# Transformer block with convolution, compressed attention, gated embedding, layer norms and MLP

A Trainium2 kernel in Tile, and a series of changes to it. Each change is traced through the code, then its result is given.

The kernel runs one block on 256 tokens of width 2048, held as two row tiles of 128. Most weights stream from DRAM through the Sync queue into staging tiles such as `raw`. ScalarE and VectorE split them into a high and a low part, and TensorE sums three partial products in PSUM, through `wstat` and `xstat` or as seven block products in the class `Seven`. Generators such as `side` are advanced between weight chunks, so that transposes, sums and evacuations are written among the matmuls. Tile orders readers and writers of each tile, and `after(ins)` adds compile-time order edges on one engine; PSUM tiles share eight one-slot tags `b0` to `b7`.

## The inputs

The reference program's inputs, by name, type and shape:

~~~text
x: float32 [1, 256, 2048]
p: float32 [1, 1, 256, 256]
w_in: float32 [1, 2048, 15408]
conv_w: float32 [1, 3, 2048]
cmp_pe_k: float32 [1, 32, 128]
cmp_w1_k: float32 [1, 4096, 256]
cmp_w2_k: float32 [1, 256, 128]
cmp_pe_v: float32 [1, 32, 128]
cmp_w1_v: float32 [1, 4096, 256]
cmp_w2_v: float32 [1, 256, 128]
w_conv_out: float32 [1, 2048, 2048]
w_attn_out: float32 [1, 2048, 2048]
w_mix_out: float32 [1, 2048, 2048]
ln1_g: float32 [1, 2048]
ln1_b: float32 [1, 2048]
w_mlp_up: float32 [1, 2048, 8192]
w_mlp_down: float32 [1, 8192, 2048]
w_ple: float32 [1, 256, 2048]
w_ple_gate: float32 [1, 2048, 2048]
ln2_g: float32 [1, 2048]
ln2_b: float32 [1, 2048]
rel_bias: float32 [32, 16]
~~~

## The kernel

This version passes the check below. Parts that the changes do not touch are left out, as marked.

~~~python
from contextlib import ExitStack, nullcontext
import numpy as np
import concourse.bass as bass
import concourse.tile as tile
from concourse import mybir
from concourse._compat import with_exitstack
from concourse.masks import make_identity
F32 = mybir.dt.float32
F32R = mybir.dt.float32r
AF = mybir.ActivationFunctionType
ALU = mybir.AluOpType
AX = mybir.AxisListType
P = 128
T = 256
NT = T // P
D = 2048
KT = D // P
DFF = 4 * D
NH, NKV, HD = 16, 4, 128
CMP_LEN, CMP_STRIDE = 32, 16
NCMP = (T - CMP_LEN) // CMP_STRIDE + 1
HID = 2 * HD
NB = 32
PLE = 256
LN_EPS = 1e-5
NEG = -1e30
ALPHA = 2.0 ** 0.25
SCALE = HD ** -0.5
GELU_C = 0.7978845608028654
LOG_STARTS = (16, 23, 32, 46, 64, 91, 128, 182)
C_BG, C_CG, C_HX, C_Q = 0, D, 2 * D, 3 * D
C_KC, C_VC, C_KS, C_VS, C_KW, C_VW = (4 * D + 512 * i for i in range(6))
C_NG = 4 * D + 512 * 6
C_MA = C_NG + 3 * NH
C_MB = C_MA + D
@with_exitstack
def block_kernel(ctx: ExitStack, tc: tile.TileContext, x, p, w_in, conv_w, cmp_pe_k, cmp_w1_k, cmp_w2_k,
# ... lines 38 to 44 left out
    const = ctx.enter_context(tc.tile_pool(name="const", bufs=1))
    big = ctx.enter_context(tc.tile_pool(name="big", bufs=1))
    wp = ctx.enter_context(tc.tile_pool(name="wp", bufs=1))
    dram = ctx.enter_context(tc.tile_pool(name="dram", bufs=1, space=bass.MemoryType.DRAM))
    psum = ctx.enter_context(tc.tile_pool(name="psum", bufs=1, space=bass.MemoryType.PSUM))
    def f32(ap):
        return ap.bitcast(F32)
    def after(ins):
        return tc.issue_after(ins) if ins is not None else nullcontext()
    def split(src, hi, lo):
        last_hi[0] = nc.scalar.activation(hi, src, AF.Copy).ins
        last_lo[0] = nc.vector.tensor_sub(lo, src, f32(hi)).ins
        return last_lo[0]
    last_hi, last_lo, last_whi, last_wlo, last_raw = [None], [None], [None], [None], [None]
    def on_rows(src):
        return src.rearrange("(k p) n -> p k n", p=P)
    def wchunk(src, nk, n, behind=None):
        raw = wp.tile([P, nk, n], F32, tag="raw", name="raw", bufs=4)
        last_raw[0] = nc.sync.dma_start(raw, src).ins
        hi = wp.tile([P, nk, n], F32R, tag="whi", name="whi", bufs=4)
        lo = wp.tile([P, nk, n], F32R, tag="wlo", name="wlo", bufs=3)
        low, high = behind if isinstance(behind, tuple) else (behind, None)
        with after(high):
            last_whi[0] = nc.scalar.activation(hi, raw, AF.Copy).ins
        with after(low):
            last_wlo[0] = nc.vector.tensor_sub(lo, raw, f32(hi)).ins
        return hi, lo
    def wstat(src, c0, mov, evac, r0=0, nk=4, ahead=None, behind=None, ps=None):
        apart = ps is not None
        if not apart:
            ps = [mm([P, 2, T]) for _ in range(2)]
        for k0 in range(0, KT, nk):
            hi, lo = wchunk(on_rows(src[r0 + k0 * P:r0 + (k0 + nk) * P, c0:c0 + 256]), nk, 256,
                            behind(k0 // nk) if behind is not None else None)
            if ahead is not None:
                for kk in range(nk):
                    ahead(k0 + kk)
            def high(kk, f):
                last_mm[0] = nc.tensor.matmul(
                    ps[f].rearrange("p a t -> p (a t)"), hi[:, kk, f * P:(f + 1) * P],
                    mov[:, k0 + kk].rearrange("p a t -> p (a t)"), start=(k0 + kk == 0),
                    stop=(k0 + kk == KT - 1), skip_group_check=True).ins
            def low(kk, f):
                last_mm[0] = nc.tensor.matmul(ps[f][:, 1, :], lo[:, kk, f * P:(f + 1) * P],
                                              mov[:, k0 + kk, 0, :], start=False, stop=False,
                                              skip_group_check=True).ins
            last = k0 + nk == KT
            parts_ = (low, high) if last and ahead is None or ahead is None and k0 // nk % 2 == 1 else (high, low)
            if apart:
                order = [(part, kk, f) for part in parts_ for f in range(2) for kk in range(nk)]
                if last:
                    order.sort(key=lambda o: o[2])
            else:
                order = [(part, kk, f) for part in parts_ for kk in range(nk) for f in range(2)]
            for part, kk, f in order:
                part(kk, f)
            yield
        for f in range(2 if evac is not None else 0):
            evac(f, ps[f][:, 0, :], ps[f][:, 1, :])
    def xstat(src, c0, n, sta, evac, r0=0, nkt=KT, ahead=None, behind=None, ps=None, kt0=0, begun=(False, False)):
        if ps is None:
            ps = [mm([P, n]) for _ in range(NT)]
        for k2 in range(nkt // 2):
            hi, lo = wchunk(on_rows(src[r0 + k2 * 256:r0 + (k2 + 1) * 256, c0:c0 + n]), 2, n,
                            behind(k2) if behind is not None else None)
            for kk in range(2):
                kt = 2 * k2 + kk
                if ahead is not None:
                    ahead(kt)
                for t in range(NT):
                    ts = slice(t * P, (t + 1) * P)
                    nc.tensor.matmul(ps[t], sta[:, kt0 + kt, 0, ts], hi[:, kk, :],
                                     start=(kt == 0 and not begun[t]), stop=False, skip_group_check=begun[t])
                    nc.tensor.matmul(ps[t], sta[:, kt0 + kt, 1, ts], hi[:, kk, :], start=False, stop=False,
                                     skip_group_check=begun[t])
                for t in range(NT):
                    ts = slice(t * P, (t + 1) * P)
                    last_mm[0] = nc.tensor.matmul(ps[t], sta[:, kt0 + kt, 0, ts], lo[:, kk, :], start=False,
                                                  stop=(kt == nkt - 1), skip_group_check=begun[t]).ins
            yield
        for t in range(NT):
            evac(t, ps[t])
    last_mm = [None]
    shared = []
    turns_of = {"mm": 0, "sc": 0}
    def psum_tile(shape, kind):
        at = {"mm": (0, 1, 2, 3), "sc": (4, 5), "tp": (6,), "po": (7,)}[kind]
        n = turns_of.get(kind, 0)
        turns_of[kind] = n + 1
        return psum.tile(shape, F32, tag=f"b{at[n % len(at)]}", name=kind)
    def mm(shape):
        if not shared:
            return psum_tile(shape, "mm")
        shared.append(None)
        return bank((len(shared) - 2) % 4)
    def bank(i):
        return psum.tile([P, 512], F32, tag=f"b{(2, 3, 0, 1, 4, 5, 6, 7)[i]}", name="s")
    def run(*gens):
        for g in gens:
            for _ in g:
                pass
    def chain(*gens):
        for g in gens:
            yield from g
    def weave(main, places, side):
        done = 0
        for at, _ in enumerate(main):
            while done < len(places) and places[done] <= at:
                next(side, None)
                done += 1
        run(side)
    def evenly(n_side, n_main):
        return [i * n_main // n_side for i in range(n_side)]
    ident = const.tile([P, P], F32, name="ident")
    make_identity(nc, ident)
    NV = (3 + 2) * KT
    vecT = const.tile([P, NV], F32, name="vecT")
    gate = const.tile([P, NT, 3 * NH], F32, name="gate")
    mhalf = const.tile([P, 1], F32, name="mhalf")
    nc.gpsimd.memset(mhalf, -0.5)
    mhalf1 = const.tile([P, 1], F32, name="mhalf1")
    X = big.tile([P, KT, 2, T], F32R, tag="X", name="xT")
    O1 = big.tile([P, 2, 8 * T], F32, tag="O", name="O1")
    craw = O1[:, 0].rearrange("p (i h t) -> p i h t", i=2, h=NKV)
    turns = ("tp", "sc", "po", "sc")
    def transposed(nat, kt, behind=None):
        if shared:
            tp = bank(5 + kt // 2 % 3).rearrange("p (k t) -> p k t", k=2)
        else:
            tp = psum_tile([P, 2, T], turns[kt // 2 % len(turns)])
        with after(behind):
            for k in range(2):
                for t in range(NT):
                    nc.tensor.transpose(tp[:, k, t * P:(t + 1) * P], nat[:, t, (kt + k) * P:(kt + k + 1) * P],
                                        ident)
        return tp
    def add_to(dst):
        def evac(f, a, b):
            nc.scalar.activation(dst[:, f, :], a, AF.Copy)
            nc.vector.tensor_add(dst[:, f, :], dst[:, f, :], b)
        return evac
    def split_to(pool, put):
        def evac(f, a, b):
            m = pool.tile([P, T], F32, tag="ev", name="ev")
            nc.scalar.activation(m, a, AF.Copy)
            nc.vector.tensor_add(m, m, b)
            split(m, *put(f))
        return evac
    def back(a, first, *dims):
        return bass.AP(tensor=a.tensor, offset=a.offset + first, ap=[list(a.ap[0])] + [list(d) for d in dims])
    att = ctx.enter_context(ExitStack())
    ap = att.enter_context(tc.tile_pool(name="att", bufs=2))
    KN = 4 * P + 16
    AT = {(0, 1): 0, (0, 0): P, (1, 0): 2 * P, (2, 0): 3 * P, (1, 1): 3 * P + 16}
    kT = ap.tile([P, NKV, 2, KN], F32R, name="kT", bufs=1)
    vn = ap.tile([P, 2, NT, 2, 512], F32R, name="vn", bufs=1)
    vst = ap.tile([P, NKV, 2, HD], F32R, name="vst", bufs=1)
    rm = ap.tile([P, 4], F32, name="rm", bufs=1)
    pc = ap.tile([P, NT, 2, 4, 16], F32R, name="pc", bufs=1)
    rd = dram.tile([NH, 384], F32, name="rd")
    with tc.tile_pool(name="front", bufs=1) as fp:
        xnat = big.tile([P, NT, D], F32, tag="B", name="xnat")
        def x_load(kt):
            nc.sync.dma_start(xnat[:, :, kt * P:(kt + 2) * P],
                              x[:, kt * P:(kt + 2) * P].rearrange("(t p) d -> p t d", p=P))
        x_split = []
        def x_turn(kt):
            tp = transposed(xnat, kt, last_mm[0])
            low = split(tp, X[:, kt:kt + 2, 0, :], X[:, kt:kt + 2, 1, :])
            x_split.append((low, last_hi[0]))
        def x_ahead(kt):
            if kt % 2 == 0 and kt + 2 < KT:
                x_load(kt + 2)
                x_turn(kt + 2)
        warm = fp.tile([P, 1], F32, name="warm")
        nc.scalar.activation(warm, mhalf, AF.Copy)
        x_load(0)
        idle = X[:, KT - 1].rearrange("p a t -> p (a t)")
        nc.vector.memset(f32(idle), 0.0)
        for _ in range(3):
            pw = psum_tile([P, 512], "po")
            last_mm[0] = nc.tensor.matmul(pw, idle[:, :P], idle, start=True, stop=True).ins
        x_turn(0)
        run(wstat(w_in, C_KC, X, add_to(craw[:, 0, 0:2]), nk=2, ahead=x_ahead, behind=lambda k: x_split[k]))
        vecs = fp.tile([NV, P], F32, name="vecs")
        nc.gpsimd.dma_start(vecs[:3 * KT, :], conv_w.rearrange("k (c p) -> (k c) p", p=P))
        nc.gpsimd.dma_start(vecs[3 * KT:4 * KT, :], ln1_g.rearrange("o (c p) -> (o c) p", p=P))
        nc.gpsimd.dma_start(vecs[4 * KT:, :], ln1_b.rearrange("o (c p) -> (o c) p", p=P))
        tp = psum_tile([P, NV], "tp")
        with after(last_mm[0]):
            nc.tensor.transpose(tp, vecs, ident[:NV, :NV])
        nc.vector.tensor_copy(vecT, tp)
        tab = fp.tile([NB + 1, NH], F32, name="tab")
        nc.vector.memset(tab, NEG)
        nc.gpsimd.dma_start(tab[:NB, :], rel_bias)
        oh = ap.tile([NB + 1, 384], F32, tag="s1", name="oh")
        nc.gpsimd.dma_start(oh, onehot)
        nc.gpsimd.dma_start(rm, rowmask)
        pr = psum_tile([NH, 384], "sc")
        with after(last_mm[0]):
            nc.tensor.matmul(pr, tab, oh, start=True, stop=True)
        rv = ap.tile([NH, 384], F32, tag="s1", name="rv")
        nc.scalar.activation(rv, pr, AF.Copy)
        nc.gpsimd.dma_start(rd, rv)
        pn = fp.tile([CMP_LEN, 2, HD], F32, name="pn")
        peT = fp.tile([P, 2, CMP_LEN], F32, name="peT")
        tp = psum_tile([P, 2, CMP_LEN], "tp")
        for i, pe in enumerate((cmp_pe_k, cmp_pe_v)):
            nc.gpsimd.dma_start(pn[:, i, :], pe[0])
            with after(last_mm[0]):
                nc.tensor.transpose(tp[:, i, :], pn[:, i, :], ident[:CMP_LEN, :CMP_LEN])
        nc.vector.tensor_copy(peT, tp)
        run(wstat(w_in, C_KC + 256, X, add_to(craw[:, 0, 2:4])))
        nb = NKV * NCMP
        blk = big.tile([P, 2, CMP_LEN, 2, NKV * NCMP], F32R, tag="B", name="blk")
        craw_v = [wstat(w_in, C_VC + 256 * h, X, add_to(craw[:, 1, 2 * h:2 * h + 2])) for h in range(2)]
        def blocks(i):
            r = craw[:, i]
            bk = O1[:, 1, :CMP_LEN * nb].rearrange("p (l h c) -> p l h c", l=CMP_LEN, h=NKV)
            for h in range(NKV):
                view = bass.AP(tensor=r.tensor, offset=r.offset + T * h,
                               ap=[list(r.ap[0]), [1, CMP_LEN], [CMP_STRIDE, NCMP]])
                with after(last_wlo[0]):
                    nc.vector.tensor_tensor(bk[:, :, h, :], view,
                                            peT[:, i, :, None].to_broadcast([P, CMP_LEN, NCMP]), op=ALU.add)
                hs_ = slice(h * NCMP, (h + 1) * NCMP)
                split(bk[:, :, h, :], blk[:, i, :, 0, hs_], blk[:, i, :, 1, hs_])
                yield
        def compress(i, w1, w2):
            w2s = fp.tile([P, 2, HD], F32, tag="w2s", name="w2s")
            nc.gpsimd.dma_start(w2s, w2[0].rearrange("(e p) d -> p e d", p=P))
            ph = psum_tile([2 * nb, HID], "po")
            for l4 in range(CMP_LEN // 4):
                hi, lo = wchunk(on_rows(w1[0][l4 * 512:(l4 + 1) * 512, :]), 4, HID)
                for part in (hi, lo):
                    for k in range(4):
                        l = 4 * l4 + k
                        nc.tensor.matmul(ph, blk[:, i, l].rearrange("p a n -> p (a n)"), part[:, k, :],
                                         start=(part is hi and l == 0), stop=(part is lo and l == CMP_LEN - 1))
                if i == 0 and l4 >= 4:
                    next(blocks_v)
                yield
            hs = fp.tile([2 * nb, HID], F32, tag="hs", name="hs")
# ... lines 288 to 294 left out
            g0 = fp.tile([P, 2, nb], F32, tag="g0", name="g0")
            g1 = fp.tile([P, 2, nb], F32, tag="g1", name="g1")
# ... lines 297 to 313 left out
            else:
                hx = fp.tile([P, 2, NKV, 8, 16], F32, name="hx")
# ... lines 316 to 330 left out
                low0 = fp.tile([P, NKV, HD], F32, name="low0")
# ... lines 332 to 336 left out
        def v_window(lo_cols):
            def evac(t, ps):
                if lo_cols:
                    split(ps, vn[:, 1, t, 0, :280], vn[:, 1, t, 1, :280])
                else:
                    split(ps[:, :232], vn[:, 1, t, 0, 280:], vn[:, 1, t, 1, 280:])
                    nc.scalar.activation(gate[:, t, :], ps[:, 232:], AF.Sigmoid)
            return evac
        def keys(i, h):
            def evac(f, a, b):
                m = ap.tile([P, T], F32, tag="ev", name="ev")
                nc.scalar.activation(m, a, AF.Copy)
                nc.vector.tensor_add(m, m, b)
                k = kT[:, 2 * h + f]
                first, step = AT[i, 0], AT[i, 1] - AT[i, 0]
                split(m.rearrange("p (k t) -> p k t", k=2),
                      *(back(k, n * KN + first, (step, 2), (1, P)) for n in range(2)))
            return evac
# ... lines 355 to 361 left out
    o = big.tile([P, NH, T], F32, tag="O", name="o")
    aT = big.tile([P, KT, 2, T], F32R, tag="B", name="aT")
    def q_block(j, q):
        def put(h):
            return split_to(ap, lambda f: (q[:, 2 * h + f, 0, :], q[:, 2 * h + f, 1, :]))
        return [wstat(w_in, C_Q + j * 512 + 256 * h, X, put(h)) for h in range(2)]
    def conv_block(cp, c):
        cg = cp.tile([P, 2, T], F32, tag="cg", name="cg")
        z = cp.tile([P, 2, T + 2], F32, tag="z", name="z")
        cv = cp.tile([P, 2, T], F32, tag="cv", name="cv")
# ... lines 372 to 381 left out
        def ev_bg(f, a, b):
            nc.scalar.activation(cg[:, f, :], a, AF.Copy)
            nc.vector.tensor_add(cg[:, f, :], cg[:, f, :], b)
            nc.vector.tensor_mul(cv[:, f, :], cv[:, f, :], cg[:, f, :])
            split(cv[:, f, :], aT[:, c + f, 0, :], aT[:, c + f, 1, :])
# ... lines 387 to 389 left out
    def attend(j, q):
        bias = ap.tile([P, 4, T], F32, tag="bias", name="bias", bufs=1)
        nc.scalar.dma_start(bias, bass.AP(tensor=rd.tensor, offset=rd.offset + 4 * j * 384,
                                          ap=[[1, P], [384, 4], [1, T]]))
        cb = ap.tile([P, NT, 4, 16], F32, tag="cb", name="cb", bufs=1)
# ... lines 395 to 398 left out
        cs = [ap.tile([P, NT, 2, 16], F32, tag="cs", name="cs") for _ in range(2)]
        def scores(g):
            hh = 4 * j + g
            s_all[g] = []
            for t in range(NT):
                s = ap.tile([P, 2, t + 1, P], F32, tag=f"s{t}", name="s")
                m = ap.tile([P, 6], F32, name="m", bufs=4)
# ... lines 406 to 439 left out
        def compressed(pair):
            s, h0 = cs[pair], 12 * j + 6 * pair
            st = ap.tile([P, 2, NT, 2], F32, tag="cst", name="cst", bufs=1)
# ... lines 443 to 455 left out
        def compressed_turn():
            tp = psum_tile([P, NT, P], "tp")
            for t in range(NT):
                nc.tensor.transpose(tp[:, t, :], f32(pc[:, t]).rearrange("p g n c -> p (g n c)"), ident)
            pcT = ap.tile([P, NT, P], F32R, tag="pcT", name="pcT", bufs=1)
            nc.scalar.activation(pcT, tp, AF.Copy)
            return pcT
        def turn(s, t, pT, g):
            tp = psum_tile([P, 2, t + 1, P], "tp")
            for b in range(2):
                for k in range(t + 1):
                    nc.tensor.transpose(tp[:, b, k, :], s[:, b, 1 - k if t and b == 0 else k], ident)
            split(tp, pT[:, 0, :, t:2 * t + 1, g, :], pT[:, 1, :, t:2 * t + 1, g, :])
        def values(pair, pT, pcT):
            po = psum_tile([P, NT, 2, P], "po")
            vs = slice(j * P, (j + 1) * P)
# ... lines 472 to 488 left out
        for g in range(4):
# ... lines 490 to 492 left out
            if g % 2 == 0:
                pT = ap.tile([P, 2, 2, 3, 2, P], F32R, tag="pT", name="pT", bufs=1)
# ... lines 495 to 503 left out
    with tc.tile_pool(name="conv", bufs=1) as cp:
        q = ap.tile([P, 4, 2, T], F32R, tag="q", name="q", bufs=1)
        run(*q_block(0, q))
        for j in range(4):
            dense = conv_block(cp, 4 * j) + conv_block(cp, 4 * j + 2)
            if j < 3:
                nxt = ap.tile([P, 4, 2, T], F32R, tag="q", name="q", bufs=1)
# ... lines 511 to 515 left out
    post = ctx.enter_context(tc.tile_pool(name="post", bufs=2))
    post.tile([P, 320], F32, tag="gap", name="gap", bufs=1)
    late = ctx.enter_context(tc.tile_pool(name="late", bufs=1))
    ya = post.tile([P, NT, D], F32, tag="Y", name="ya", bufs=1)
    def sums_to(m, dst):
        sa = post.tile([P, 4, P], F32, tag="pn", name="sa", bufs=1)
        step = m.ap[1][0]
        nc.vector.tensor_sub(sa[:, 0:2, :], back(m, P, (-P, 2), (1, P)), back(m, step + P, (-step, 2), (1, P)))
        nc.vector.tensor_sub(sa[:, 2, :], sa[:, 0, :], m[:, 0, :P])
        nc.vector.tensor_add(sa[:, 3, :], sa[:, 2, :], m[:, 1, :P])
        split(sa, dst[:, :, 0, :], dst[:, :, 1, :])
    class Seven:
        def __init__(self, rows, c0, mat, raw, t, forms, b, t0, n=8, p0=0):
            self.rows, self.c0, self.mat, self.raw, self.t, self.forms, self.b, self.t0, self.n, self.p0 = (
                rows, c0, mat, raw, t, forms, b, t0, n, p0)
            self.raws, self.ts, self.sums, self.acc, self.onto, self.first = {}, {}, {}, {}, {}, p0
            self.joined = ()
        def load(self, p):
            self.raws[p] = self.raw(p)
            with after(last_raw[0]):
                nc.sync.dma_start(self.raws[p], self.rows[:, p, :, self.c0:self.c0 + 1024])
        def b_forms(self, p):
            b = self.forms[:, self.b(p):self.b(p) + 4]
            split(back(self.raws[p], 0, (1536, 2), (1, 512)), b[:, 0:2], b[:, 2:4])
        def t_sums(self, p):
# ... lines 541 to 553 left out
        def products(self, p, which):
            b, t0 = self.b(p), self.t0
            for n in which:
# ... lines 557 to 560 left out
                if p == self.first:
                    if n in self.onto:
                        self.acc[n] = self.onto[n]
                    elif n not in self.acc:
                        self.acc[n] = bank({1: 2, 3: 3, 5: 4, 7: 5, 6: 6, 4: 7}[n])
                for i, (a, w) in enumerate(((0, hi), (1, hi), (0, lo))):
                    last_mm[0] = nc.tensor.matmul(self.acc[n], first[:, a, :], self.forms[:, w, :],
                                                  start=(p == self.first and i == 0 and n not in self.onto),
                                                  stop=(p == self.n - 1 and i == 2 and n not in self.joined),
                                                  skip_group_check=n in self.onto or n in self.joined).ins
        def second(self, own):
            for q in range(self.p0, self.n, 2):
                ps = self.onto.get(2) or (self.acc[1] if own is None else own)
                nk = min(2, self.n - q)
                hi, lo = wchunk(self.rows[:, q:q + nk, 1, self.c0:self.c0 + 512], nk, 512)
                for k in range(nk):
                    for i, (a, w) in enumerate(((0, hi), (1, hi), (0, lo))):
                        last_mm[0] = nc.tensor.matmul(ps, self.mat[:, 2 * (q + k) + 1, a, 0:P], w[:, k, :],
                                                      start=(own is not None and q + k == 0 and i == 0),
                                                      stop=(q + k == self.n - 1 and i == 2),
                                                      skip_group_check=own is None).ins
                yield
    def in_pairs(w):
        return w.rearrange("(q k p) n -> p q k n", k=2, p=P)
    def gate_seven(c_gate, raw):
        return Seven(in_pairs(w_in), c_gate + 1024, X, raw,
                     lambda p: [post.tile([P, 2, 512], F32, tag="m2", name="t") for _ in range(2)], None,
                     lambda p: 0, 4)
    def side(sv, tag):
        def x_sums(p):
            m = post.tile([P, 2, T], F32, tag=tag, name="m", bufs=1 if tag == "pT" else 2)
            nc.vector.tensor_add(m, f32(sv.mat[:, 2 * p:2 * p + 2, 0, :]), f32(sv.mat[:, 2 * p:2 * p + 2, 1, :]))
            sv.sums[p] = sv.forms[:, 12 + p % 2 * 2:14 + p % 2 * 2].rearrange("p a (c b t) -> p (a c) b t", c=2, b=2)
            sums_to(m, sv.sums[p])
        if not sv.raws:
            sv.load(0)
            yield
        for i in range(4 * sv.n + 1):
            p, r = divmod(i, 4)
            if r == 0 and p > 0:
                sv.products(p - 1, (5, 7, 6, 4))
            if p < sv.n:
                if r == 0:
                    x_sums(p)
                    sv.b_forms(p)
                elif r == 1:
                    sv.t_sums(p)
                    if p < sv.n - 1:
                        sv.load(p + 1)
                elif r == 2:
                    sv.t_forms(p)
                else:
                    sv.products(p, (1, 3))
            yield
    def branch(c_gate, w, sta, sv, g, put, after_seven, last_two, close_at, meanwhile=lambda: iter(())):
        sg = {}
        def gate_block(j):
            sg[j] = post.tile([P, NT, 512], F32, tag="sg", name="sg")
            return xstat(w_in, c_gate + j * 512, 512, X,
                         lambda t, ps: nc.scalar.activation(sg[j][:, t, :], ps, AF.Sigmoid), ps=[bank(0), bank(1)])
        def out_block(j, banks, ahead=None):
            return xstat(w, j * 512, 512, sta, lambda t, ps: put(j, t, ps, sg[j][:, t, :]), ps=banks, ahead=ahead)
        sevens = side(sv, "pT")
# ... lines 624 to 629 left out
        u = [post.tile([P, 2, 512], F32, tag="m2", name="u") for _ in range(2)]
# ... lines 631 to 653 left out
        return sg
    def put_a(j, t, ps, sg):
        nc.vector.tensor_mul(ya[:, t, j * 512:(j + 1) * 512], ps, sg)
    seven_a = gate_seven(C_MA, lambda p: late.tile([P, 2, 1024], F32, tag="rs", name="rs", bufs=1))
    seven_a.forms = post.tile([P, 16, 512], F32R, tag="C", name="forms", bufs=1)
# ... lines 659 to 661 left out
    def o_split():
        oT.append(post.tile([P, KT, 2, T], F32R, tag="C", name="oT", bufs=1))
    def o_turn(j, sg):
        def ahead(kt):
            k = kt // 4 if j == 2 else kt // 2
            if (kt % 4 == 0 if j == 2 else kt % 2 == 0) and k < 4:
                c = 2 * k + 8 * (j - 2)
                with after(last_whi[0]), after(last_wlo[0]):
                    split(o[:, c:c + 2, :], oT[0][:, c:c + 2, 0, :], oT[0][:, c:c + 2, 1, :])
        return ahead
    seven_b = gate_seven(C_MB, lambda p: tr[-1][:, p % 2])
    tr = []
    def next_load():
        tr.append(big.tile([P, 2, 2, 1024], F32, tag="O", name="tr"))
        seven_b.load(0)
        yield
    branch(C_MA, w_conv_out, aT, seven_a, ya[:, :, 1024:], put_a, o_split, o_turn, (0, 2, 3, 5, 6), next_load)
    seven_b.forms = big.tile([P, 16, 512], F32R, tag="B", name="forms")
    g_mix = late.tile([P, NT, 1024], F32, tag="rs", name="g", bufs=1)
    mixes = []
    def put_mix(j, t, ps, sg):
        nc.vector.tensor_mul(sg, ps, sg)
        nc.vector.tensor_add(sg, sg, ya[:, t, j * 512:(j + 1) * 512])
    def mix_tile():
        mixes.append(big.tile([P, KT, 2, T], F32R, tag="B", name="mix"))
    def mix_turn(todo):
        def ahead(kt):
            if kt in todo:
                j, nat, k = todo[kt]
                k0 = 4 * j + k
                tp = transposed(nat, k)
                split(tp, mixes[0][:, k0:k0 + 2, 0, :], mixes[0][:, k0:k0 + 2, 1, :])
        return ahead
    def mix_turns(j, sg):
        if j == 2:
            return mix_turn({6: (0, sg[0], 0), 8: (0, sg[0], 2), 10: (1, sg[1], 0), 12: (1, sg[1], 2)})
        return mix_turn({4: (2, sg[2], 0), 8: (2, sg[2], 2)})
    sg = branch(C_MB, w_attn_out, oT[0], seven_b, g_mix, put_mix, mix_tile, mix_turns, (0, 2, 3, 5, 6))
    mix = mixes[0]
    xres = post.tile([P, NT, D], F32, tag="C", name="xres", bufs=1)
    pn = post.tile([P, NT, PLE], F32, name="pn", bufs=1)
    nc.scalar.dma_start(pn, p.rearrange("(t p) d -> p t d", p=P))
    pT = post.tile([P, 2, 2, T], F32R, name="pT", bufs=1)
    tp = transposed(pn, 0)
    split(tp, pT[:, :, 0, :], pT[:, :, 1, :])
    y = post.tile([P, NT, D], F32, tag="Y", name="y", bufs=1)
    stats = post.tile([P, NT, 4, 6], F32, tag="st", name="stats", bufs=1)
    def moments(t, stats):
        mv = post.tile([P, 2], F32, tag="mv", name="mv")
        nc.vector.bn_aggr(mv, stats[:, t].rearrange("p a b -> p (a b)"))
        r = post.tile([P, 1], F32, tag="r", name="r")
        nc.vector.tensor_scalar(r, mv[:, 1:2], LN_EPS, None, op0=ALU.add)
        r2 = post.tile([P, 1], F32, tag="r2", name="r2")
        nc.gpsimd.tensor_tensor(r2, r, mhalf, op=ALU.pow)
        return mv[:, 0:1], r2
    sv_mix = Seven(in_pairs(w_mix_out), 0, mix, lambda p: tr[-1][:, p % 2],
                   lambda p: [post.tile([P, 2, 512], F32, tag="m2", name="t") for _ in range(2)],
                   big.tile([P, 16, 512], F32R, tag="X", name="forms"), lambda p: 0, 4, n=4)
    def mix_block(j, banks, k0=0, ahead=None):
        cs = slice(j * 512, (j + 1) * 512)
        def ev(t, ps):
            if k0:
                nc.vector.tensor_add(y[:, t, cs], y[:, t, cs], ps)
            else:
                nc.vector.scalar_tensor_tensor(y[:, t, cs], xres[:, t, cs], ALPHA, ps, op0=ALU.mult, op1=ALU.add)
            nc.vector.bn_stats(stats[:, t, j, :], y[:, t, cs])
        return xstat(w_mix_out, j * 512, 512, mix, ev, r0=k0 * P, nkt=KT - k0, ps=banks, ahead=ahead, kt0=k0)
    def x_again():
        for i in range(17):
            if i in (1, 5, 9, 13):
                cs = slice((2, 3, 0, 1)[i // 4] * 512, (2, 3, 0, 1)[i // 4] * 512 + 512)
                with after(last_raw[0]):
                    nc.sync.dma_start(xres[:, :, cs], x[:, cs].rearrange("(t p) d -> p t d", p=P))
            yield
    def mix_close():
        a = sv_mix.acc
        u = [post.tile([P, 2, 512], F32, tag="m2", name="u") for _ in range(2)]
# ... lines 739 to 764 left out
    C = post.tile([P, 2, NT * D], F32, tag="C", name="ple_gb", bufs=1)
    ple = C[:, 0].rearrange("p (t d) -> p t d", t=NT)
    gb = C[:, 1].rearrange("p (t d) -> p t d", t=2)
    x1 = big.tile([P, KT, 2, T], F32R, tag="X", name="x1")
    mv1 = post.tile([P, NT, 2], F32, name="mv1", bufs=1)
    r1 = post.tile([P, 2, NT], F32, name="r1", bufs=1)
# ... lines 771 to 775 left out
    def x1_norm(j):
        cs = slice(j * 512, (j + 1) * 512)
        for t in range(NT):
            last = nc.vector.tensor_scalar(y[:, t, cs], y[:, t, cs], mom[t][0], mom[t][1],
                                           op0=ALU.subtract, op1=ALU.mult)
        return last.ins
    x1_lo = []
    def x1_turn(kt0):
        tp = transposed(y, kt0, last_mm[0])
        m = post.tile([P, 2, T], F32, tag="m2", name="m", bufs=2)
        for k in range(2):
            kt = kt0 + k
            g, b = vecT[:, 3 * KT + kt:3 * KT + kt + 1], vecT[:, 4 * KT + kt:4 * KT + kt + 1]
            with after(last_hi[0]):
                nc.scalar.activation(m[:, k, :], tp[:, k, :], AF.Identity, bias=b, scale=g)
        x1_lo.append(split(m, x1[:, kt0:kt0 + 2, 0, :], x1[:, kt0:kt0 + 2, 1, :]))
    def times_g(half):
        cs = slice(half * 1024, half * 1024 + 1024)
        for t in range(NT):
            with after(last_wlo[0]):
                nc.vector.tensor_mul(y[:, t, cs], y[:, t, cs], gb[:, 0, cs])
        nc.gpsimd.dma_start(y[:, :, cs], bass.AP(tensor=ln1_b.tensor, offset=ln1_b.offset + half * 1024,
                                                 ap=[[0, P], [0, NT], [1, 1024]]), accum_op=ALU.add)
    def residual(c0, n):
        for t in range(NT):
            v = y[:, t, c0:c0 + n]
            with after(last_wlo[0]):
                nc.vector.scalar_tensor_tensor(v, v, ALPHA, ple[:, t, c0:c0 + n], op0=ALU.mult, op1=ALU.add)
    def gb_load(dst, i, v):
        with after(last_wlo[0]):
            nc.vector.memset(dst[:, i, 0:1], 0.0)
        nc.gpsimd.dma_start(dst[:, i, :], v.to_broadcast([P, D]))
    def steps_of(*calls):
        for f, *args in calls:
            f(*args)
            yield
# ... lines 812 to 821 left out
    x1_turn(4)
    def x1_ahead(kt):
        if kt % 4 == 0 and kt + 8 < KT:
            with tc.issue_after(x1_lo[kt // 2]):
                x1_norm(kt // 4 + 2)
        if kt % 2 == 0 and kt + 6 < KT:
            x1_turn(kt + 6)
    tr_g = big.tile([P, 2, 2, 1024], F32, tag="O", name="tr")
    t_g = late.tile([P, 4, 512], F32, tag="rs", name="tg", bufs=1)
    sv_g = Seven(in_pairs(w_ple_gate), 1024, x1, lambda p: tr_g[:, p % 2], lambda p: (t_g[:, 0:2], t_g[:, 2:4], t_g),
                 big.tile([P, 16, 512], F32R, tag="B", name="forms"), lambda p: 0, 4, n=3)
    (n11, n21), (n12, n22) = (bank(0), bank(3)), (bank(2), bank(1))
    def gated(t, j, v):
        nc.scalar.activation(v, v, AF.Sigmoid)
        with after(last_wlo[0]):
            nc.vector.tensor_mul(ple[:, t, j * 512:(j + 1) * 512], v, ple[:, t, j * 512:(j + 1) * 512])
    def gate_block(j, ps, **more):
        def ev_gate(t, ps):
            sg = post.tile([P, 512], F32, tag="sg", name="sg")
            nc.scalar.activation(sg, ps, AF.Sigmoid)
            cs = slice(j * 512, (j + 1) * 512)
            nc.vector.tensor_mul(ple[:, t, cs], sg, ple[:, t, cs])
        return xstat(w_ple_gate, j * 512, 512, x1, ev_gate, ps=ps, **more)
    def rest(j, ps, begun):
        return xstat(w_ple_gate, j * 512, 512, x1, lambda t, ps: None, r0=6 * P, nkt=10, ps=ps, kt0=6, begun=begun)
    pairs = side(sv_g, "pT")
    first_hi = last_hi[0]
    for i, _ in enumerate(gate_block(0, [bank(0), bank(1)], ahead=x1_ahead,
                                     behind=lambda k2: x1_lo[k2 - 1] if k2 else normed)):
        if i == 4:
            sv_g.acc.update({1: bank(5), 3: n12, 5: bank(6), 7: bank(7), 6: bank(4), 4: n21})
            sv_g.joined = (3, 4)
        if i == 5:
            gb_load(gb, 0, ln1_g)
        if i == 0:
            next(pairs)
        if i >= 3:
            with after(x1_lo[2]), after(first_hi):
                next(pairs)
    for i, _ in enumerate(chain(rest(2, [n11, n21], (False, True)), rest(3, [n12, n22], (True, False)))):
        next(pairs, None)
        if i in (4, 6):
            times_g(i // 2 - 2)
    run(pairs)
    sv_g.onto = {2: n11}
    run(sv_g.second(None))
    a = sv_g.acc
    u, w = [post.tile([P, 2, 512], F32, tag="m2", name="u", bufs=2) for _ in range(2)]
    z00 = post.tile([P, 512], F32, tag="sg", name="z")
    for v in (u[:, 0], z00):
        nc.scalar.activation(v, a[1], AF.Copy)
    nc.vector.tensor_add(u[:, 0], u[:, 0], a[6])
    def gate_close():
        for i, (dst, v, v2, op) in enumerate((
                (w[:, 0], a[5], u[:, 0], ALU.subtract), (u[:, 1], u[:, 0], a[7], ALU.add),
                (w[:, 1], a[5], u[:, 1], ALU.subtract), (w[:, 0], n12, w[:, 0], ALU.add),
                (u[:, 1], n21, u[:, 1], ALU.add), (w[:, 1], n22, w[:, 1], ALU.add), (z00, n11, z00, ALU.add))):
            with after(last_wlo[0]):
                nc.vector.tensor_tensor(dst, v, v2, op=op)
            if i % 2 == 1:
                yield
        residual(0, 512)
        yield
        for t, j, v in ((0, 3, w[:, 0]), (1, 2, u[:, 1]), (1, 3, w[:, 1]), (0, 2, z00)):
            gated(t, j, v)
            yield
        residual(1024, 1024)
    weave(gate_block(1, [bank(5), bank(4)]), (0, 1, 2, 3, 4, 5, 6, 7), gate_close())
    residual(512, 512)
    stats2 = post.tile([P, NT, 4, 6], F32, tag="st", name="stats2", bufs=1)
    def finish(t, turned=()):
        mu, rs = moments(t, stats2)
        if turned:
            tp = bank(4)
            nc.tensor.transpose(tp[0:1, 0:P], mu, ident)
            row = post.tile([1, P], F32, name="row", bufs=1)
            nc.scalar.activation(row, tp[0:1, 0:P], AF.Copy, scale=-1.0)
        for c0 in range(0, D, 512):
            v, g, b = y[:, t, c0:c0 + 512], gb2[:, 0, c0:c0 + 512], gb2[:, 1, c0:c0 + 512]
            if c0 // 512 in turned:
                nc.tensor.matmul(turned[c0 // 512], row, gb2[0:1, 0, c0:c0 + 512], start=False, stop=True,
                                 skip_group_check=True)
            else:
                nc.vector.scalar_tensor_tensor(v, v, mu, g, op0=ALU.subtract, op1=ALU.mult)
        for c0 in range(0, D, 512):
            v, b = y[:, t, c0:c0 + 512], gb2[:, 1, c0:c0 + 512]
            w = turned[c0 // 512] if c0 // 512 in turned else v
            halves = ((0, 256, nc.sync), (256, 512, nc.scalar)) if c0 == (1024 if turned else 1536) else ((0, 512, nc.sync),)
            for a0, a1, queue in halves:
                nc.vector.scalar_tensor_tensor(v[:, a0:a1], w[:, a0:a1], rs, b[:, a0:a1], op0=ALU.mult, op1=ALU.add)
                queue.dma_start(out[t * P:(t + 1) * P, c0 + a0:c0 + a1], v[:, a0:a1])
    def up(c, p, banks):
        ps = [b.rearrange("p (a t) -> p a t", a=2) for b in banks]
        yield from wstat(w_mlp_up, c * 2048 + p * 256, x1, None, ps=ps)
        ab = post.tile([P, 2, 2, T], F32, tag="m2", name="ab", bufs=2)
# ... lines 917 to 923 left out
        if p < sv.n:
            if p == 5 and c < 3:
                sv.sums[p] = post.tile([P, 4, 2, P], F32R, tag="pT", name="sums", bufs=1)
            else:
                sv.sums[p] = post.tile([P, 4, 2, P], F32R, tag="sg", name="sums")
            sums_to(m, sv.sums[p])
    def down(c, j, banks, nkt=KT):
        cs = slice(j * 512, (j + 1) * 512)
        def ev(t, ps):
            nc.vector.tensor_add(y[:, t, cs], y[:, t, cs], ps)
            if c == 3:
                nc.vector.bn_stats(stats2[:, t, j, :], y[:, t, cs])
# ... lines 936 to 938 left out
    def up_banks(c, p):
        a, b = (0, 1) if p > 1 else ((0, 1), (6, 7))[p] if c == 0 else ((0, 3), (1, 2))[p]
        return [bank(a), bank(b)]
    for c in range(4):
        h = big.tile([P, KT, 2, T], F32R, tag="B", name="h")
        forms = post.tile([P, 16, 512], F32R, tag="C", name="forms", bufs=1)
        tr = big.tile([P, 8, 512], F32, tag="O", name="tr")
        tf = tr[:, 0:4]
        def raw(p):
            if p % 2 == 0:
                return late.tile([P, 2, 1024], F32, tag="rs", name="rs", bufs=1)
            return tr[:, 4:8].rearrange("p (k a) n -> p k (a n)", k=2)
# ... lines 951 to 953 left out
        prep = (sv.b_forms, sv.t_sums, sv.t_forms)
        def quarters(c0):
            return [y[:, t, a:a + 512] for t in range(2) for a in (c0, c0 + 512)]
        def close(a, u, y00, y01, y10, y11):
# ... lines 958 to 986 left out
        for i in range(5):
# ... lines 988 to 998 left out
            if i == 3:
                u = [post.tile([P, 2, 512], F32, tag="m2", name="u", bufs=2) for _ in range(2)]
# ... lines 1001 to 1033 left out
    wh = big.tile([P, KT, 512], F32R, tag="X", name="wh")
    wl = []
    def last_weights():
        raws = []
        def load(k):
            rows = on_rows(w_mlp_down[(3 * KT + k) * P:(3 * KT + k + (4 if k == 0 else 2)) * P, 3 * 512:])
            if k == 0:
                two = late.tile([P, 4, 512], F32, tag="rs", name="rawl", bufs=1)
                raws.extend((two[:, 0:2], two[:, 2:4]))
                raw = two
            else:
                raws.append(post.tile([P, 2, 512], F32, tag="pT", name="rawl", bufs=1) if k == 4 else
                            post.tile([P, 2, 512], F32, tag="sg", name="rawl") if k in (6, 8) else
                            wp.tile([P, 2, 512], F32, tag="raw", name="rawl", bufs=4))
                raw = raws[-1]
            last_raw[0] = nc.sync.dma_start(raw, rows).ins
# ... lines 1050 to 1062 left out
    for i in range(8):
        if i == 3:
            sv.products(7, (1, 3, 5, 7, 6, 4))
            wl.append(post.tile([P, KT, 512], F32R, tag="C", name="wl", bufs=1))
# ... lines 1067 to 1069 left out
        if i == 2:
            gb2 = big.tile([P, 2, D], F32, tag="O", name="gb2")
            gb_load(gb2, 0, ln2_g)
            gb_load(gb2, 1, ln2_b)
        if i == 3:
            u = [post.tile([P, 2, 512], F32, tag="m2", name="u", bufs=2) for _ in range(2)]
# ... lines 1076 to 1079 left out
    def block_stats(j, t):
        with after(last_wlo[0]):
            nc.vector.bn_stats(stats2[:, t, j, :], y[:, t, j * 512:(j + 1) * 512])
# ... lines 1083 to 1094 left out
    yg = post.tile([P, 2, 512], F32, tag="m2", name="yg")
# ... lines 1096 to 1127 left out
def _rowmask():
    e = np.zeros((2, 4, 16, 4), np.float32)
    for g in range(2):
        e[g, 0, :, 2 * g] = e[g, 2, :, 2 * g] = e[g, 1, :, 2 * g + 1] = 1.0
    return e.reshape(P, 4)
_INS = ['x', 'p', 'w_in', 'conv_w', 'cmp_pe_k', 'cmp_w1_k', 'cmp_w2_k', 'cmp_pe_v', 'cmp_w1_v', 'cmp_w2_v',
        'w_conv_out', 'w_attn_out', 'w_mix_out', 'ln1_g', 'ln1_b', 'w_mlp_up', 'w_mlp_down', 'w_ple',
        'w_ple_gate', 'ln2_g', 'ln2_b', 'rel_bias']
_OUTS = [((1, 256, 2048), 'float32')]
def kernel(**inputs):
# ... lines 1138 to 1146 left out
    for name, a in given.items():
        arrays[f"in_{name}_dram"] = a
        args.append(nc.dram_tensor(f"in_{name}_dram", a.shape, _mybir.dt.from_np(a.dtype), kind="ExternalInput").ap())
    for i, (shape, dtype) in enumerate(_OUTS):
        dt = _mybir.dt.from_np(np.dtype(dtype))
        args.append(nc.dram_tensor(f"out_{i}_dram", shape, dt, kind="ExternalOutput").ap())
# ... lines 1153 to 1158 left out
~~~

## The check

Each version is built for the chip and then run in the instruction-level simulator with its race detector on. The run must end, and the outputs must be finite and agree with the reference within bounds. A version can fail by a data race (a PSUM bank conflict among them), a semaphore race, a deadlock, NaN or inf, wrong values, a read of memory that it has not written, or a refusal by the build. The simulator fills memory that was never written with NaN and refuses most reads of bytes that still belong to an earlier tile. Tile gives a tile its slot at its first write; tiles of one tag take their slots in the order in which the code first writes them, while other ready work may be reordered; a deadlock over slots is found when the kernel is built.

## Change 1, to the kernel above

~~~diff
--- before.py
+++ after.py
@@ -851,12 +851,13 @@
         if i == 4:
             sv_g.acc.update({1: bank(5), 3: n12, 5: bank(6), 7: bank(7), 6: bank(4), 4: n21})
             sv_g.joined = (3, 4)
+            sv_g.onto = {4: n21}
         if i == 5:
             gb_load(gb, 0, ln1_g)
         if i == 0:
             next(pairs)
-        if i >= 3:
-            with after(x1_lo[2]), after(first_hi):
+        if i >= 5:
+            with after(x1_lo[-1]), after(first_hi):
                 next(pairs)
     for i, _ in enumerate(chain(rest(2, [n11, n21], (False, True)), rest(3, [n12, n22], (True, False)))):
         next(pairs, None)
~~~

The change names `n21` as the existing target of product 4 in `sv_g.onto` and advances `pairs` inside `gate_block(0, ...)` from step 5 instead of step 3, behind `x1_lo[-1]`. Two things are to be checked: whether exactly one `start=True` matmul opens `n21`, ahead of all others into it, and whether product 3 opens `n12` before `rest(3, ...)` adds to it.

`pairs` is advanced once at `i == 0`, for `sv.load(0)`, and then through steps 0, 1 and 2 at `i` = 5, 6 and 7; none of these calls `products`. Product 4 first runs in step 4, after the second yield of `rest(2, [n11, n21], (False, True))`. The first matmul into `n21` is therefore the one of `rest(2, ...)` at `kt == 0`. There `begun[1]` is True, so `start=(kt == 0 and not begun[t])` is False. Product 4 does not start either, because 4 is in `self.onto`. No `start=True` ever reaches `n21`.

`n21` is `bank(3)` on tag `b1`, a one-slot tag that matmul tiles have used since the first `mm`. The Trainium skill's page "PSUM — Partial Sum Buffer" says that a matmul without the clearing flag adds wherever an earlier matmul left the written bit set. So that first matmul reads an earlier tile's bytes, which the simulator refuses; a chip would add stale sums.

Product 3 is in order: step 3 opens `n12` after the first yield, and `rest(3, ...)` begins after the fifth.

Verdict: it reads memory that it has not written, or goes out of bounds.

Result: the version read memory that it had not written, or went out of bounds.

~~~text
RuntimeError: Attempt to read data for psum tensor s_9475 (id: 277) accessed memory that's potentially conflicting with
  - s_9430 (line 141, id: 273)
~~~

## Change 2, to the kernel above

~~~diff
--- before.py
+++ after.py
@@ -101,7 +101,7 @@
             yield
         for f in range(2 if evac is not None else 0):
             evac(f, ps[f][:, 0, :], ps[f][:, 1, :])
-    def xstat(src, c0, n, sta, evac, r0=0, nkt=KT, ahead=None, behind=None, ps=None, kt0=0, begun=(False, False)):
+    def xstat(src, c0, n, sta, evac, r0=0, nkt=KT, ahead=None, behind=None, ps=None, kt0=0, begun=(False, False), open_=False):
         if ps is None:
             ps = [mm([P, n]) for _ in range(NT)]
         for k2 in range(nkt // 2):
@@ -114,13 +114,13 @@
                 for t in range(NT):
                     ts = slice(t * P, (t + 1) * P)
                     nc.tensor.matmul(ps[t], sta[:, kt0 + kt, 0, ts], hi[:, kk, :],
-                                     start=(kt == 0 and not begun[t]), stop=False, skip_group_check=begun[t])
+                                     start=(kt == 0 and not begun[t]), stop=False, skip_group_check=open_)
                     nc.tensor.matmul(ps[t], sta[:, kt0 + kt, 1, ts], hi[:, kk, :], start=False, stop=False,
-                                     skip_group_check=begun[t])
+                                     skip_group_check=open_)
                 for t in range(NT):
                     ts = slice(t * P, (t + 1) * P)
                     last_mm[0] = nc.tensor.matmul(ps[t], sta[:, kt0 + kt, 0, ts], lo[:, kk, :], start=False,
-                                                  stop=(kt == nkt - 1), skip_group_check=begun[t]).ins
+                                                  stop=(kt == nkt - 1), skip_group_check=open_).ins
             yield
         for t in range(NT):
             evac(t, ps[t])
@@ -566,8 +566,8 @@
                 for i, (a, w) in enumerate(((0, hi), (1, hi), (0, lo))):
                     last_mm[0] = nc.tensor.matmul(self.acc[n], first[:, a, :], self.forms[:, w, :],
                                                   start=(p == self.first and i == 0 and n not in self.onto),
-                                                  stop=(p == self.n - 1 and i == 2 and n not in self.joined),
-                                                  skip_group_check=n in self.onto or n in self.joined).ins
+                                                  stop=(p == self.n - 1 and i == 2),
+                                                  skip_group_check=n in self.onto).ins
         def second(self, own):
             for q in range(self.p0, self.n, 2):
                 ps = self.onto.get(2) or (self.acc[1] if own is None else own)
@@ -843,7 +843,7 @@
             nc.vector.tensor_mul(ple[:, t, cs], sg, ple[:, t, cs])
         return xstat(w_ple_gate, j * 512, 512, x1, ev_gate, ps=ps, **more)
     def rest(j, ps, begun):
-        return xstat(w_ple_gate, j * 512, 512, x1, lambda t, ps: None, r0=6 * P, nkt=10, ps=ps, kt0=6, begun=begun)
+        return xstat(w_ple_gate, j * 512, 512, x1, lambda t, ps: None, r0=6 * P, nkt=10, ps=ps, kt0=6, begun=begun, open_=True)
     pairs = side(sv_g, "pT")
     first_hi = last_hi[0]
     for i, _ in enumerate(gate_block(0, [bank(0), bank(1)], ahead=x1_ahead,
@@ -851,14 +851,15 @@
         if i == 4:
             sv_g.acc.update({1: bank(5), 3: n12, 5: bank(6), 7: bank(7), 6: bank(4), 4: n21})
             sv_g.joined = (3, 4)
+            sv_g.onto = {4: n21}
         if i == 5:
             gb_load(gb, 0, ln1_g)
         if i == 0:
             next(pairs)
-        if i >= 3:
-            with after(x1_lo[2]), after(first_hi):
+        if i >= 5:
+            with after(x1_lo[-1]), after(first_hi):
                 next(pairs)
-    for i, _ in enumerate(chain(rest(2, [n11, n21], (False, True)), rest(3, [n12, n22], (True, False)))):
+    for i, _ in enumerate(chain(rest(2, [n11, n21], (False, False)), rest(3, [n12, n22], (True, False)))):
         next(pairs, None)
         if i in (4, 6):
             times_g(i // 2 - 2)
~~~

The change advances `pairs` later, has `rest(2, ...)` start `n21` with product 4 adding onto it, and ties group-check skipping to a new `open_` flag instead of `begun` and `joined`. Two things are to be checked: whether the `start=True` matmul of `rest(2, ...)` into `n21` precedes product 4's first, and whether product 3's checked group in `n12` admits the matmuls of `rest(3, ...)`.

`pairs` runs steps 0 to 2 at `i` = 5, 6 and 7 of `gate_block(0, ...)`. Step 3, `products(p, (1, 3))`, follows the first yield of `rest(2, ...)`, and step 4, with product 4, follows the second. `rest(2, ...)` has `begun` False for both tiles, so its `kt == 0` matmul, in the first chunk, opens `n21` with `start=True`. Product 4 finds 4 in `sv_g.onto` and never starts. Tile keeps the matmuls into one tile in code order, so both sums stay in `n21`.

Product 3 is not in `onto`, so its matmuls are checked. They start `n12` at `p == 0` after the first yield, go on at `p == 1` after the fifth, and stop at `p == 2` after the ninth. `rest(3, ...)` fills chunks six to ten. `begun[0]` is True there, so it never restarts `n12`, and `open_=True` exempts its matmuls from the check. Its own `stop` falls in chunk ten, after product 3 has closed. Every checked matmul thus lies inside one open group.

Verdict: it passes the check.

Result: the version passed the check.

## Change 3, to the kernel above

~~~diff
--- before.py
+++ after.py
@@ -205,31 +205,89 @@
     with tc.tile_pool(name="front", bufs=1) as fp:
         xnat = big.tile([P, NT, D], F32, tag="B", name="xnat")
         def x_load(kt):
-            nc.sync.dma_start(xnat[:, :, kt * P:(kt + 2) * P],
-                              x[:, kt * P:(kt + 2) * P].rearrange("(t p) d -> p t d", p=P))
+            with after(last_raw[0]):
+                last_raw[0] = nc.sync.dma_start(xnat[:, :, kt * P:(kt + 2) * P],
+                                                x[:, kt * P:(kt + 2) * P].rearrange("(t p) d -> p t d", p=P)).ins
         x_split = []
-        def x_turn(kt):
+        def x_turn(kt, apart):
             tp = transposed(xnat, kt, last_mm[0])
-            low = split(tp, X[:, kt:kt + 2, 0, :], X[:, kt:kt + 2, 1, :])
-            x_split.append((low, last_hi[0]))
-        def x_ahead(kt):
-            if kt % 2 == 0 and kt + 2 < KT:
-                x_load(kt + 2)
-                x_turn(kt + 2)
+            if apart:
+                for k in range(2):
+                    with after(last_lo[0]):
+                        low = split(tp[:, k], X[:, kt + k, 0, :], X[:, kt + k, 1, :])
+                    x_split.append((low, last_hi[0]))
+            else:
+                low = split(tp, X[:, kt:kt + 2, 0, :], X[:, kt:kt + 2, 1, :])
+                x_split.extend([(low, last_hi[0])] * 2)
         warm = fp.tile([P, 1], F32, name="warm")
         nc.scalar.activation(warm, mhalf, AF.Copy)
         x_load(0)
         idle = X[:, KT - 1].rearrange("p a t -> p (a t)")
-        nc.vector.memset(f32(idle), 0.0)
-        for _ in range(3):
-            pw = psum_tile([P, 512], "po")
-            last_mm[0] = nc.tensor.matmul(pw, idle[:, :P], idle, start=True, stop=True).ins
-        x_turn(0)
-        run(wstat(w_in, C_KC, X, add_to(craw[:, 0, 0:2]), nk=2, ahead=x_ahead, behind=lambda k: x_split[k]))
+        for i, v in enumerate((1.0, -0.75)):
+            nc.vector.memset(f32(idle)[:, i::2], v)
+        def idles(n, cols):
+            for _ in range(n):
+                pw = psum_tile([P, 512], "po")
+                with after(last_mm[0]):
+                    last_mm[0] = nc.tensor.matmul(pw[:, :cols], idle[:, :P], idle[:, :cols], start=True, stop=True).ins
+        def on_sync(dst, src):
+            with after(last_raw[0]):
+                last_raw[0] = nc.sync.dma_start(dst, src).ins
+        def piece(k0, nk):
+            raw = wp.tile([P, nk, 512], F32, tag="raw", name="raw", bufs=4)
+            on_sync(raw, on_rows(w_in[k0 * P:(k0 + nk) * P, C_KC:C_KC + 512]))
+            return raw
+        sizes = [1] * 6 + [2] * 5
+        starts = [sum(sizes[:i]) for i in range(len(sizes))]
+        raws = {i: piece(starts[i], 1) for i in range(2)}
+        x_load(2)
+        raws.update({i: piece(starts[i], 1) for i in (2, 3)})
+        x_load(4)
+        x_load(6)
+        idles(3, 512)
+        x_turn(0, True)
+        idles(2, 256)
+        ps = [mm([P, 2, T]) for _ in range(4)]
+        for i, (k0, nk) in enumerate(zip(starts, sizes)):
+            if k0 >= 6 and k0 + 2 < KT:
+                x_load(k0 + 2)
+            raw = raws.pop(i, None)
+            if raw is None:
+                raw = piece(k0, nk)
+            hi = wp.tile([P, nk, 512], F32R, tag="whi", name="whi", bufs=4)
+            lo = wp.tile([P, nk, 512], F32R, tag="wlo", name="wlo", bufs=3)
+            low, high = x_split[k0]
+            with after(high):
+                last_whi[0] = nc.scalar.activation(hi, raw, AF.Copy).ins
+            with after(low):
+                last_wlo[0] = nc.vector.tensor_sub(lo, raw, f32(hi)).ins
+            steps = [(part, kk, f) for part in (0, 1) for kk in range(nk) for f in range(4)]
+            if k0 + nk == KT:
+                steps.sort(key=lambda o: o[2])
+            for n, (part, kk, f) in enumerate(steps):
+                if n == 2 and k0 % 2 == 0 and k0 + 2 < KT:
+                    x_turn(k0 + 2, k0 == 0)
+                w, mov = (lo, X[:, k0 + kk, 0]) if part else (hi, X[:, k0 + kk].rearrange("p a t -> p (a t)"))
+                with after(last_mm[0]):
+                    last_mm[0] = nc.tensor.matmul(
+                        ps[f][:, 1, :] if part else ps[f].rearrange("p a t -> p (a t)"), w[:, kk, f * P:(f + 1) * P],
+                        mov, start=(k0 + kk == 0 and not part), stop=(k0 + kk == KT - 1 and part == 1),
+                        skip_group_check=True).ins
+            if i == 3:
+                held = last_wlo[0]
+        keep = add_to(craw[:, 0])
+        for f in range(4):
+            keep(f, ps[f][:, 0, :], ps[f][:, 1, :])
+        last_pool = [None]
+        def on_pool(dst, src):
+            with after(last_pool[0]):
+                last_pool[0] = nc.gpsimd.dma_start(dst, src).ins
         vecs = fp.tile([NV, P], F32, name="vecs")
-        nc.gpsimd.dma_start(vecs[:3 * KT, :], conv_w.rearrange("k (c p) -> (k c) p", p=P))
-        nc.gpsimd.dma_start(vecs[3 * KT:4 * KT, :], ln1_g.rearrange("o (c p) -> (o c) p", p=P))
-        nc.gpsimd.dma_start(vecs[4 * KT:, :], ln1_b.rearrange("o (c p) -> (o c) p", p=P))
+        with after(held):
+            nc.vector.memset(vecs[:, 0:1], 0.0)
+        on_pool(vecs[:3 * KT, :], conv_w.rearrange("k (c p) -> (k c) p", p=P))
+        on_pool(vecs[3 * KT:4 * KT, :], ln1_g.rearrange("o (c p) -> (o c) p", p=P))
+        on_pool(vecs[4 * KT:, :], ln1_b.rearrange("o (c p) -> (o c) p", p=P))
         tp = psum_tile([P, NV], "tp")
         with after(last_mm[0]):
             nc.tensor.transpose(tp, vecs, ident[:NV, :NV])
@@ -250,11 +308,10 @@
         peT = fp.tile([P, 2, CMP_LEN], F32, name="peT")
         tp = psum_tile([P, 2, CMP_LEN], "tp")
         for i, pe in enumerate((cmp_pe_k, cmp_pe_v)):
-            nc.gpsimd.dma_start(pn[:, i, :], pe[0])
+            on_pool(pn[:, i, :], pe[0])
             with after(last_mm[0]):
                 nc.tensor.transpose(tp[:, i, :], pn[:, i, :], ident[:CMP_LEN, :CMP_LEN])
         nc.vector.tensor_copy(peT, tp)
-        run(wstat(w_in, C_KC + 256, X, add_to(craw[:, 0, 2:4])))
         nb = NKV * NCMP
         blk = big.tile([P, 2, CMP_LEN, 2, NKV * NCMP], F32R, tag="B", name="blk")
         craw_v = [wstat(w_in, C_VC + 256 * h, X, add_to(craw[:, 1, 2 * h:2 * h + 2])) for h in range(2)]
@@ -272,7 +329,7 @@
                 yield
         def compress(i, w1, w2):
             w2s = fp.tile([P, 2, HD], F32, tag="w2s", name="w2s")
-            nc.gpsimd.dma_start(w2s, w2[0].rearrange("(e p) d -> p e d", p=P))
+            on_pool(w2s, w2[0].rearrange("(e p) d -> p e d", p=P))
             ph = psum_tile([2 * nb, HID], "po")
             for l4 in range(CMP_LEN // 4):
                 hi, lo = wchunk(on_rows(w1[0][l4 * 512:(l4 + 1) * 512, :]), 4, HID)
~~~

The change computes all four key heads of `craw` in one 512-column pass, with smaller first weight pieces and explicit ordering of matmuls, sync loads and several Pool loads. Two things are to be checked: whether the `after` chains and the four `raw` slots admit an order without a cycle, and whether each `X` block and `x_split[k0]` entry is written before the matmuls or splits that use it.

`tc.issue_after(ins)` takes an instruction that already exists, so each `after` edge points from earlier code to later code, as the data dependencies do. Slots remain. `raws` holds pieces 0 to 3 before any is used, which fills the four `raw` slots exactly. Piece 4 is loaded in iteration 4, when the activation and the subtraction that read piece 0 are already written. `whi` with four slots, `wlo` with three and the PSUM tags of the transposes wait only for instructions written earlier. `held` comes from iteration 3, and nothing in the loop reads `vecs`. The order of the code meets every wait, so there is no cycle.

Each `x_turn(kt)` brings `x_split` to `kt + 2` entries. `x_turn(0, True)` precedes the loop, and each even `k0` below 14 calls `x_turn(k0 + 2, ...)` at `n == 2` of at least eight steps. All 11 pieces therefore find their blocks and entries. `x_load` covers 0, 2, 4 and 6 beforehand, and `k0 + 2` at the top of iterations with `k0` 6 to 12. `idle`, block 15, is overwritten only by the turn of 14.

Verdict: it passes the check.

Result: the version passed the check.

## Change 4, on top of change 3

~~~diff
--- before.py
+++ after.py
@@ -294,10 +294,10 @@
         nc.vector.tensor_copy(vecT, tp)
         tab = fp.tile([NB + 1, NH], F32, name="tab")
         nc.vector.memset(tab, NEG)
-        nc.gpsimd.dma_start(tab[:NB, :], rel_bias)
+        on_pool(tab[:NB, :], rel_bias)
         oh = ap.tile([NB + 1, 384], F32, tag="s1", name="oh")
-        nc.gpsimd.dma_start(oh, onehot)
-        nc.gpsimd.dma_start(rm, rowmask)
+        on_pool(oh, onehot)
+        on_pool(rm, rowmask)
         pr = psum_tile([NH, 384], "sc")
         with after(last_mm[0]):
             nc.tensor.matmul(pr, tab, oh, start=True, stop=True)
~~~

The change issues the loads of `tab`, `oh` and `rm` through `on_pool`, so that each is ordered behind the previous Pool load in that chain. Two things are to be checked: whether the `last_pool` chain, with the `memset` of `tab` and the `s1` slot of `oh`, contains no cycle, and whether the matmul into `pr` still waits for `tab` and `oh` to land.

The chain now runs through three loads of `vecs`, then `tab`, `oh`, `rm`, two loads of `pn` and later `w2s`. Each edge starts at a load already written. The first load of `vecs` waits for a `memset` behind `held`, a subtraction in iteration 3 of the key loop, which depends on nothing in this chain. The `memset` of `tab` is a Vector instruction written ahead of the load of `tab`, and it uses no data from a Pool load. `oh` is the first tile of tag `s1` in a pool with `bufs=2`, and `rv` takes the second slot, so `oh` waits for no release. The store of `rv` to `rd` is outside the chain. No circle can close.

The matmul into `pr` reads `tab` and `oh`. The Trainium skill's page "DMA: Bandwidth & Descriptors" says that only the completion semaphore shows that data has landed, not queue position. Tile generates those waits from the reads themselves, and an order edge removes none of them. Row 32 of `tab` keeps `NEG` from the `memset`, and rows 0 to 31 come from the load.

Verdict: it passes the check.

Result: the version passed the check.

## Change 5, on top of change 2

~~~diff
--- before.py
+++ after.py
@@ -566,8 +566,8 @@
                 for i, (a, w) in enumerate(((0, hi), (1, hi), (0, lo))):
                     last_mm[0] = nc.tensor.matmul(self.acc[n], first[:, a, :], self.forms[:, w, :],
                                                   start=(p == self.first and i == 0 and n not in self.onto),
-                                                  stop=(p == self.n - 1 and i == 2),
-                                                  skip_group_check=n in self.onto).ins
+                                                  stop=(p == self.n - 1 and i == 2 and n not in self.joined),
+                                                  skip_group_check=n in self.onto or n in self.joined).ins
         def second(self, own):
             for q in range(self.p0, self.n, 2):
                 ps = self.onto.get(2) or (self.acc[1] if own is None else own)
~~~

The change makes `Seven.products` again withhold `stop` and skip the group check for products listed in `joined`. Two things are to be checked: whether `n12` and `n21` hold all contributions from `rest` and products 3 and 4 before `gate_close` reads them, and whether each bank is opened by one `start=True` matmul that precedes every other matmul into it.

Each `rest` call has `nkt=10`, that is five chunks and three matmuls per `kt`, so 30 matmuls go into `n21` and 30 into `n12`. Products 3 and 4 add nine each, three for every `p` from 0 to 2. Steps 3 to 12 of `pairs` follow the ten yields one by one, so the last product 4 is written in the loop. `gate_close` is advanced only by the later `weave`, and Tile makes its reads wait for all of these matmuls. Withholding `stop` loses nothing here: the Trainium skill's page "PSUM — Partial Sum Buffer" reports that the last-matmul flag has no observable effect on hardware, and the same change lets these matmuls skip the group check.

`n21` is opened by `rest(2, ...)` at `kt == 0` in the first chunk; product 4 follows in step 4 and, being in `onto`, does not start. `n12` is opened by product 3 at `p == 0` in step 3. `rest(3, ...)` begins with the sixth chunk and has `begun[0]` True. Each bank has one start, ahead of all else. All matmuls into both now skip the group check, through `joined` or `open_`.

Verdict: it passes the check.

Result: the version passed the check.

## Change 6, on top of change 2

~~~diff
--- before.py
+++ after.py
@@ -113,10 +113,8 @@
                     ahead(kt)
                 for t in range(NT):
                     ts = slice(t * P, (t + 1) * P)
-                    nc.tensor.matmul(ps[t], sta[:, kt0 + kt, 0, ts], hi[:, kk, :],
-                                     start=(kt == 0 and not begun[t]), stop=False, skip_group_check=open_)
-                    nc.tensor.matmul(ps[t], sta[:, kt0 + kt, 1, ts], hi[:, kk, :], start=False, stop=False,
-                                     skip_group_check=open_)
+                    nc.tensor.matmul(ps[t], sta[:, kt0 + kt, 0, ts], hi[:, kk, :], start=(kt == 0), stop=False)
+                    nc.tensor.matmul(ps[t], sta[:, kt0 + kt, 1, ts], hi[:, kk, :], start=False, stop=False)
                 for t in range(NT):
                     ts = slice(t * P, (t + 1) * P)
                     last_mm[0] = nc.tensor.matmul(ps[t], sta[:, kt0 + kt, 0, ts], lo[:, kk, :], start=False,
@@ -529,7 +527,6 @@
             self.rows, self.c0, self.mat, self.raw, self.t, self.forms, self.b, self.t0, self.n, self.p0 = (
                 rows, c0, mat, raw, t, forms, b, t0, n, p0)
             self.raws, self.ts, self.sums, self.acc, self.onto, self.first = {}, {}, {}, {}, {}, p0
-            self.joined = ()
         def load(self, p):
             self.raws[p] = self.raw(p)
             with after(last_raw[0]):
@@ -839,56 +836,16 @@
         def ev_gate(t, ps):
             sg = post.tile([P, 512], F32, tag="sg", name="sg")
             nc.scalar.activation(sg, ps, AF.Sigmoid)
-            cs = slice(j * 512, (j + 1) * 512)
             nc.vector.tensor_mul(ple[:, t, cs], sg, ple[:, t, cs])
-        return xstat(w_ple_gate, j * 512, 512, x1, ev_gate, ps=ps, **more)
-    def rest(j, ps, begun):
-        return xstat(w_ple_gate, j * 512, 512, x1, lambda t, ps: None, r0=6 * P, nkt=10, ps=ps, kt0=6, begun=begun, open_=True)
-    pairs = side(sv_g, "pT")
-    first_hi = last_hi[0]
-    for i, _ in enumerate(gate_block(0, [bank(0), bank(1)], ahead=x1_ahead,
-                                     behind=lambda k2: x1_lo[k2 - 1] if k2 else normed)):
-        if i == 4:
-            sv_g.acc.update({1: bank(5), 3: n12, 5: bank(6), 7: bank(7), 6: bank(4), 4: n21})
-            sv_g.joined = (3, 4)
-            sv_g.onto = {4: n21}
-        if i == 5:
-            gb_load(gb, 0, ln1_g)
-        if i == 0:
-            next(pairs)
-        if i >= 5:
-            with after(x1_lo[-1]), after(first_hi):
-                next(pairs)
-    for i, _ in enumerate(chain(rest(2, [n11, n21], (False, False)), rest(3, [n12, n22], (True, False)))):
-        next(pairs, None)
-        if i in (4, 6):
-            times_g(i // 2 - 2)
-    run(pairs)
-    sv_g.onto = {2: n11}
-    run(sv_g.second(None))
-    a = sv_g.acc
-    u, w = [post.tile([P, 2, 512], F32, tag="m2", name="u", bufs=2) for _ in range(2)]
-    z00 = post.tile([P, 512], F32, tag="sg", name="z")
-    for v in (u[:, 0], z00):
-        nc.scalar.activation(v, a[1], AF.Copy)
-    nc.vector.tensor_add(u[:, 0], u[:, 0], a[6])
-    def gate_close():
-        for i, (dst, v, v2, op) in enumerate((
-                (w[:, 0], a[5], u[:, 0], ALU.subtract), (u[:, 1], u[:, 0], a[7], ALU.add),
-                (w[:, 1], a[5], u[:, 1], ALU.subtract), (w[:, 0], n12, w[:, 0], ALU.add),
-                (u[:, 1], n21, u[:, 1], ALU.add), (w[:, 1], n22, w[:, 1], ALU.add), (z00, n11, z00, ALU.add))):
-            with after(last_wlo[0]):
-                nc.vector.tensor_tensor(dst, v, v2, op=op)
-            if i % 2 == 1:
-                yield
-        residual(0, 512)
-        yield
-        for t, j, v in ((0, 3, w[:, 0]), (1, 2, u[:, 1]), (1, 3, w[:, 1]), (0, 2, z00)):
-            gated(t, j, v)
-            yield
-        residual(1024, 1024)
-    weave(gate_block(1, [bank(5), bank(4)]), (0, 1, 2, 3, 4, 5, 6, 7), gate_close())
-    residual(512, 512)
+        places, side = (((), ()),
+                        ((0, 4), ((gb_load, gb, 0, ln1_g), (gb_load, gb, 1, ln1_b))),
+                        ((1, 2, 3, 4, 5, 6), [(residual, 0, i) for i in range(4)] + [(residual, 1, 0), (residual, 1, 1)]),
+                        ((1, 2, 3, 4, 6), ((residual, 1, 2), (residual, 1, 3), (residual, 2, 0), (residual, 2, 1),
+                                           (residual, 2, 2))))[j]
+        weave(xstat(w_ple_gate, j * 512, 512, x1, ev_gate, ahead=x1_ahead if j == 0 else None,
+                    behind=(lambda k2: x1_lo[k2 - 1] if k2 else normed) if j == 0 else None),
+              places, steps_of(*side))
+    residual(2, 3)
     stats2 = post.tile([P, NT, 4, 6], F32, tag="st", name="stats2", bufs=1)
     def finish(t, turned=()):
         mu, rs = moments(t, stats2)
~~~

The change removes the `sv_g` product path, `rest` and `gate_close`, puts a `weave` of `xstat` and `steps_of` inside `gate_block`, and simplifies flags in `xstat`. Two things are to be checked: whether `gate_block` runs for every `j`, so that `x1_ahead` fills `x1` and `ple` is gated, and whether the `residual` calls cover every column of `y` under the signature `residual(c0, n)`.

`def gate_block(j, ps, **more)` still stands, and the new `weave(xstat(w_ple_gate, ...` is part of its body. The diff deletes both calls, `gate_block(0, ...)` and `gate_block(1, ...)`, and adds none. The body never runs, so no `xstat` carries `ahead=x1_ahead`. It is `x1_ahead` that calls `x1_turn(kt + 6)` for `kt` 0, 2, 4, 6 and 8, which writes blocks 6 to 15 of `x1`. These ten blocks stay unwritten, and `ple` stays ungated.

`x1` takes tag `X` of `big`, with one slot, and has the size of the `forms` tile of `sv_mix` on that tag: 16 × 512 values per partition. In `up`, `wstat(w_mlp_up, ..., x1, None, ps=ps)` walks four blocks per chunk, and the chunk with `k0 == 4` reads `mov[:, 6]`. Those bytes still belong to `forms`, and the read is refused.

`residual(2, 3)` is a second fault. Under `residual(c0, n)` it updates `y[:, t, 2:5]`, three columns of 2048. That spoils values, which are compared only after the run, and the read of `x1` ends the run first.

Verdict: it reads memory that it has not written, or goes out of bounds.

Result: the version read memory that it had not written, or went out of bounds.

~~~text
RuntimeError: Attempt to read data for sbuf tensor x1_9342 (id: 1309) accessed memory that's potentially conflicting with
  - forms_8669 (line 716, id: 1211)
~~~
